# A change to a kernel

A Trainium2 kernel in Tile for eight cores. Each change is traced through the code before it is run; then its result is given, and at the end why.

## The reference

~~~python
import math
import jax, jax.numpy as jnp
from jax import lax
import numpy as np
D_MODEL = 1024
BATCH = 1
SEQ = 1024
DEPTH = 2
N_MIXERS = 2
N_META = 16
POOL_WINDOWS = (2, 4, 8, 16)
N_POOL_GROUPS = len(POOL_WINDOWS)
POOL_GC = D_MODEL // N_POOL_GROUPS
HEAD_DIM = 64
N_HEADS = D_MODEL // (2 * HEAD_DIM)
V_DIM = 2 * HEAD_DIM
Q_BLOCK = 128
N_BUCKETS = 32
MAX_DISTANCE = 128
D_FF = ((8 * D_MODEL + 3 * 256 - 1) // (3 * 256)) * 256
N_POOL_LAYERS = (DEPTH + 1) // 2
N_ATTN_LAYERS = DEPTH // 2
RMS_EPS = 1e-6
NEG_INF = -1e30
kernel_name = "hybrid_pool_diffattn_swiglu"
def rms_norm(x, g):
    xf = x.astype(jnp.float32)
    y = xf * lax.rsqrt(jnp.mean(xf * xf, axis=-1, keepdims=True) + RMS_EPS)
    return (y * g.astype(jnp.float32)).astype(x.dtype)
def pool_mixer(h, w_groups, scale):
    B, L, D = h.shape
    hf = h.astype(jnp.float32)
    c0 = jnp.concatenate([jnp.zeros((B, 1, D), jnp.float32), jnp.cumsum(hf, axis=1)], axis=1)
    t = jnp.arange(L)
    outs = []
    for g, w in enumerate(POOL_WINDOWS):
        sl = slice(g * POOL_GC, (g + 1) * POOL_GC)
        cg = c0[:, :, sl]
        lead = jnp.concatenate([jnp.zeros((B, w - 1, POOL_GC), jnp.float32), cg[:, : L + 1 - w]], axis=1)
        cnt = jnp.minimum(t + 1, w).astype(jnp.float32)[None, :, None]
        pooled = (cg[:, 1:] - lead) / cnt - hf[:, :, sl]
        outs.append(pooled.astype(h.dtype) @ w_groups[g])
    return jnp.concatenate(outs, axis=-1) * scale
def t5_causal_bucket(rel):
    n = jnp.maximum(rel, 0)
    max_exact = N_BUCKETS // 2
    nf = jnp.maximum(n, max_exact).astype(jnp.float32)
    large = max_exact + (jnp.log(nf / max_exact) / math.log(MAX_DISTANCE / max_exact)
                         * (N_BUCKETS - max_exact)).astype(jnp.int32)
    large = jnp.minimum(large, N_BUCKETS - 1)
    return jnp.where(n < max_exact, n, large)
def diff_attention(h, w_qkv, w_o, lq1, lk1, lq2, lk2, subln_g, rel_bias, lambda_init):
    B, L, D = h.shape
    Lp = ((L + Q_BLOCK - 1) // Q_BLOCK) * Q_BLOCK
    pad = ((0, 0), (0, Lp - L), (0, 0))
    qkv = h @ w_qkv
    q, k, v = jnp.split(qkv, 3, axis=-1)
    q = jnp.pad(q, pad).reshape(B, Lp, N_HEADS, 2, HEAD_DIM).transpose(0, 2, 3, 1, 4)
    k = jnp.pad(k, pad).reshape(B, Lp, N_HEADS, 2, HEAD_DIM).transpose(0, 2, 3, 1, 4)
    v = jnp.pad(v, pad).reshape(B, Lp, N_HEADS, V_DIM).transpose(0, 2, 1, 3).astype(jnp.float32)
    lam = (jnp.exp(jnp.sum(lq1.astype(jnp.float32) * lk1.astype(jnp.float32)))
           - jnp.exp(jnp.sum(lq2.astype(jnp.float32) * lk2.astype(jnp.float32))) + lambda_init)
    scale = 1.0 / math.sqrt(HEAD_DIM)
    kpos = jnp.arange(Lp)
    def block(i):
        q0 = i * Q_BLOCK
        qb = lax.dynamic_slice_in_dim(q, q0, Q_BLOCK, axis=3)
        rel = (q0 + jnp.arange(Q_BLOCK))[:, None] - kpos[None, :]
        bias = rel_bias[t5_causal_bucket(rel)].astype(jnp.float32).transpose(2, 0, 1)
        s = jnp.einsum('bhmqd,bhmkd->bhmqk', qb, k).astype(jnp.float32) * scale + bias[None, :, None]
        s = jnp.where(rel >= 0, s, NEG_INF)
        p = jax.nn.softmax(s, axis=-1)
        a = p[:, :, 0] - lam * p[:, :, 1]
        return jnp.einsum('bhqk,bhkv->bhqv', a, v)
    o = lax.map(block, jnp.arange(Lp // Q_BLOCK))
    o = o.transpose(1, 0, 3, 2, 4).reshape(B, Lp, N_HEADS, V_DIM)[:, :L]
    o = rms_norm(o, subln_g) * (1.0 - lambda_init)
    return o.reshape(B, L, D).astype(h.dtype) @ w_o
def swiglu(h, w_gate, w_up, w_down):
    return (jax.nn.silu(h @ w_gate) * (h @ w_up)) @ w_down
def setup_float32(seed: int = 0) -> dict:
    key = jax.random.key(0)
    ks = jax.random.split(key, 20)
    f32 = jnp.float32
    nrm = lambda k, s, sc: jax.random.normal(k, s, f32) * sc
    D, F = D_MODEL, D_FF
    return {
        "x": nrm(ks[0], (BATCH, SEQ, D), 1.0),
        "meta_tokens": nrm(ks[1], (N_META, D), 1.0),
        "rel_bias": nrm(ks[2], (N_BUCKETS, N_HEADS), 0.5),
        "mix_norm_g": 1.0 + nrm(ks[3], (DEPTH, D), 0.05),
        "ffn_norm_g": 1.0 + nrm(ks[4], (DEPTH, D), 0.05),
        "pool_w": nrm(ks[5], (N_POOL_LAYERS, N_POOL_GROUPS, POOL_GC, POOL_GC), POOL_GC ** -0.5),
        "pool_scale": 1.0 + nrm(ks[6], (N_POOL_LAYERS, D), 0.1),
        "attn_w_qkv": nrm(ks[7], (N_ATTN_LAYERS, D, 3 * D), D ** -0.5),
        "attn_w_o": nrm(ks[8], (N_ATTN_LAYERS, D, D), D ** -0.5),
        "lambda_q1": nrm(ks[9], (N_ATTN_LAYERS, HEAD_DIM), 0.1),
        "lambda_k1": nrm(ks[10], (N_ATTN_LAYERS, HEAD_DIM), 0.1),
        "lambda_q2": nrm(ks[11], (N_ATTN_LAYERS, HEAD_DIM), 0.1),
        "lambda_k2": nrm(ks[12], (N_ATTN_LAYERS, HEAD_DIM), 0.1),
        "subln_g": 1.0 + nrm(ks[13], (N_ATTN_LAYERS, V_DIM), 0.05),
        "ffn_w_gate": nrm(ks[14], (DEPTH, D, F), D ** -0.5),
        "ffn_w_up": nrm(ks[15], (DEPTH, D, F), D ** -0.5),
        "ffn_w_down": nrm(ks[16], (DEPTH, F, D), F ** -0.5),
        "final_norm_g": 1.0 + nrm(ks[17], (D,), 0.05),
    }
def reference_float32(x, meta_tokens, rel_bias, mix_norm_g, ffn_norm_g, pool_w, pool_scale,
              attn_w_qkv, attn_w_o, lambda_q1, lambda_k1, lambda_q2, lambda_k2, subln_g,
              ffn_w_gate, ffn_w_up, ffn_w_down, final_norm_g):
    B = x.shape[0]
    meta = jnp.broadcast_to(meta_tokens.astype(x.dtype)[None], (B, N_META, D_MODEL))
    h = jnp.concatenate([meta, x], axis=1)
    for i in range(DEPTH):
        hn = rms_norm(h, mix_norm_g[i])
        j = i // N_MIXERS
        if i % N_MIXERS == 0:
            h = h + pool_mixer(hn, pool_w[j], pool_scale[j])
        else:
            lambda_init = 0.8 - 0.6 * math.exp(-0.3 * i)
            h = h + diff_attention(hn, attn_w_qkv[j], attn_w_o[j], lambda_q1[j], lambda_k1[j],
                                   lambda_q2[j], lambda_k2[j], subln_g[j], rel_bias, lambda_init)
        h = h + swiglu(rms_norm(h, ffn_norm_g[i]), ffn_w_gate[i], ffn_w_up[i], ffn_w_down[i])
    h = rms_norm(h, final_norm_g)
    return h[:, N_META:]
_drawn_inputs = setup_float32
def setup_float32(seed=0):
    import zlib
    import numpy as np
    out = dict(_drawn_inputs(seed))
    spreads = {}
    factors = {}
    for name, (base, spread) in spreads.items():
        noise = np.random.default_rng([zlib.crc32(name.encode()), seed]).standard_normal(out[name].shape)
        drawn = base * np.exp(spread * noise) if base else spread * noise
        out[name] = __import__('jax').numpy.asarray(drawn.astype(out[name].dtype))
    for name, factor in factors.items():
        out[name] = (out[name] * factor).astype(out[name].dtype)
    return out
def setup_inputs():
    return {k: jnp.asarray(v).astype(jnp.bfloat16) for k, v in setup_float32(0).items()}
def reference(**inputs):
    out = reference_float32(**{k: v.astype(jnp.float32) for k, v in inputs.items()})
    return jax.tree.map(lambda v: v.astype(jnp.bfloat16), out)
~~~

## The kernel

This version passes the check below. Parts that the changes do not touch are left out, as marked.

~~~python
import math
from contextlib import ExitStack
import ml_dtypes
import numpy as np
import concourse.bass as bass
from concourse import mybir
from concourse.libnrt import ArmIdentity
from concourse.replica_groups import get_dma_mask_from_physical
BF = mybir.dt.bfloat16
F32 = mybir.dt.float32
A = mybir.AluOpType
AF = mybir.ActivationFunctionType
X = mybir.AxisListType.X
POOL = mybir.EngineType.Pool
GROUP = [list(range(8))]
WINDOWS = (2, 4, 8, 16)
D, FH, KT = 1024, 1408, 8
NF = FH // 128
EPS = 1e-6
LN_EXP = "natural_log_exp_and_others"
LAMBDA_INIT = 0.8 - 0.6 * math.exp(-0.3)
def input_shard_spec():
    return {}
def _bf(a):
    return np.ascontiguousarray(a).astype(ml_dtypes.bfloat16)
def _band_main():
    m = np.zeros((128, 5, 128), np.float32)
    k = np.arange(128)[:, None]
    n = np.arange(128)[None, :]
    for w, win in enumerate(WINDOWS):
        d = n - k
        m[:, w, :] = np.where((d >= 0) & (d < win), 1.0 / win, 0.0) - (d == 0)
    m[:, 4, :] = np.eye(128)
    return _bf(m.reshape(128, 640))
def _band_halo():
    out = np.zeros((8, 48, 5, 260), np.float32)
    for r in range(8):
        for half, owner in ((0, r), (1, r ^ 1)):
            base = half * 130
            halo = {}
            if owner == 0:
                for j in range(16):
                    halo[j - 16] = 32 + j
            else:
                for j in range(16):
                    halo[j - 16] = half * 16 + j
# ... lines 47 to 56 left out
            for c in range(2):
                out[r, 32 + 2 * owner + c, 4, base + 128 + c] = 1.0
    return _bf(out.reshape(8, 48, 1300))
def _bucket(rel):
    n = np.maximum(rel, 0)
    nf = np.maximum(n, 16).astype(np.float32)
    large = 16 + (np.log(nf / np.float32(16)) / np.float32(math.log(8.0)) * np.float32(16)).astype(np.int32)
    return np.where(n < 16, n, np.minimum(large, 31))
def _bias_onehot():
    m = np.zeros((33, 512), np.float32)
    for z in range(512):
        rel = 319 - z
        if rel < 0:
            m[32, z] = -1e30
        else:
            m[_bucket(np.array(rel)), z] += 1.0
            m[31, z] -= 1.0
    return _bf(m)
def _pieces(lo, hi):
    while lo < hi:
        e = min(hi, (lo // 512 + 1) * 512)
        yield lo, e
        lo = e
def kernel(tc, ins, outs):
# ... lines 81 to 85 left out
    class Ordered:
        def __init__(self, eng):
            self._eng = eng
        def __getattr__(self, name):
            fn = getattr(self._eng, name)
            def call(*a, **k):
                return tc.keep_in_program_order(fn(*a, **k))
            return call
    VE, AC, GP, SP = Ordered(nc.vector), Ordered(nc.scalar), Ordered(nc.gpsimd), Ordered(nc.sync)
    def mm(*a, **k):
        return tc.keep_in_program_order(nc.tensor.matmul(*a, **k))
    def act_set(name):
        tc.keep_in_program_order(nc.scalar.preload_act_table_set(name))
    def touch(dst, src):
        GP.tensor_copy(dst, src)
    nc.scalar.preload_act_table_set(LN_EXP)
    pid = nc.sync.partition_id()
    half = pid % 2
# ... lines 104 to 114 left out
    dram = es.enter_context(tc.tile_pool(name="dramp", bufs=1, space=bass.MemoryType.DRAM))
    hall = shared.tile([128, KT, 1040], BF, name="hall")
    recv = shared.tile([128, KT, 130], BF, name="recv")
    rall = shared.tile([128, 1040], F32, name="rall")
    oall = [shared.tile([128, 8, 64], BF, name=f"oall{h}") for h in range(2)]
    p0 = tc.sbuf_pool(name="p0", bufs=1)
    P0 = p0.__enter__()
    xo = P0.tile([128, D], BF, name="xo")
    xp = P0.tile([128, D], BF, name="xp")
    xh = P0.tile([128, D], BF, name="xh")
    wz = const.tile([128, 512], BF, name="wz")
    GP.memset(wz[:], 0.0)
    VE.memset(xh[:], 0.0)
    band = const.tile([128, 5, 128], BF, name="band")
    halo = P0.tile([128, 5, 260], BF, name="halo")
    VE.memset(halo[:], 0.0)
    gv = const.tile([41, 128], BF, name="gv")
    pw = P0.tile([128, 4, 2, 256], BF, name="pw")
# ... lines 133 to 146 left out
    def wtile(name, shape, tag):
        return wpool.tile(shape, BF, name=name, tag=tag)
    CH = ((0, 256), (256, 640), (640, 1024), (1024, 1408))
# ... lines 150 to 163 left out
    relb = const.tile([33, 1], BF, name="relb")
    VE.memset(relb[:], 1.0)
    SP.dma_start(out=relb[0:32, :], in_=ins["rel_bias"][:, bass.ds(pid, 1)])
    anti = const.tile([128, 128], BF, name="anti")
    SP.dma_start(out=anti[:], in_=anti_d[:, :])
    oh = const.tile([33, 512], BF, name="oh")
    SP.dma_start(out=oh[:], in_=oh_d[:, :])
    lam4 = const.tile([128, 4, 64], BF, name="lam4")
    for i, nme in enumerate(("lambda_q1", "lambda_k1", "lambda_q2", "lambda_k2")):
        SP.dma_start(out=lam4[:, i, :], in_=bass.AP(ins[nme], 0, [[0, 128], [1, 64]]))
    gfin = const.tile([128, 512], BF, name="gfin")
    SP.dma_start(out=wo, in_=ins["attn_w_o"][0].rearrange("(k p) f -> p k f", p=128))
    ones = const.tile([128, 128], BF, name="ones")
    VE.memset(ones[:], 1.0)
    ident2 = const.tile([128, 128], BF, name="ident2")
    epsc = const.tile([128, 1], F32, name="epsc")
    VE.memset(epsc[:], EPS)
    lnh = const.tile([128, 1], F32, name="lnh")
    VE.memset(lnh[:], math.log(0.5))
    gT = const.tile([128, 41], F32, name="gT")
    def fold(t):
        for w in (4, 2, 1):
            VE.tensor_tensor(t[:, 0:w, :], t[:, 0:w, :], t[:, w:2 * w, :], A.add)
    def rstd_of(out, ss, n, bias=0.0):
        AC.activation(out, ss, AF.Ln, scale=1.0 / n, bias=epsc[:])
        AC.activation(out, out, AF.Exp, scale=-0.5, bias=bias)
    h1 = const.tile([128, KT, 260], BF, name="h1")
    h2 = const.tile([128, KT, 130], BF, name="h2")
    rs3 = const.tile([128, 2, 64], F32, name="rs3")
    neglam = const.tile([128, 1], F32, name="neglam")
    tb = const.tile([128, 320], BF, name="tb")
    gsub = const.tile([128, 1], F32, name="gsub")
    ps0 = tc.psum_pool(name="ps0", bufs=8)
    PS = ps0.__enter__()
    def bank(name="bk"):
        return PS.tile([128, 512], F32, name=name, tag="bk")
    pwm = bank("pwm")
    for i in range(9):
        mm(pwm[:], wz[:, 0:128], wz[:], start=True, stop=True, skip_group_check=True)
    ss = P0.tile([128, 3], F32, name="ss")
    junk = P0.tile([128, D], BF, name="junk")
    sq = const.tile([128, KT, 260], BF, name="sq")
# ... lines 206 to 209 left out
    rs = P0.tile([128, 3], F32, name="rs")
    rstd_of(rs[:], ss[:], D)
    scaled = {}
    for j, (nm, np_, bw, width) in enumerate((("o", 128, band, 128), ("p", 128, band, 128), ("h", 128, halo, 260))):
        sb = P0.tile([np_, 4, width], BF, name="sb" + nm)
        VE.tensor_scalar(sb[:], bw[:, 0:4, :], rs[0:np_, j:j + 1], None, A.mult)
        scaled[nm] = sb
    xT = P0.tile([128, KT, 260], BF, name="xT")
    pl = P0.tile([128, KT, 260], BF, name="pl")
    def mix(m, w, dst):
        c = slice(128 * m, 128 * m + 128)
        p = bank()
        mm(p[:, 0:128], xo[:, c], scaled["o"][:, w, :], start=True, stop=False, skip_group_check=True)
        mm(p[:, 130:258], xp[:, c], scaled["p"][:, w, :], start=False, stop=False, skip_group_check=True)
        mm(p[:, 0:260], xh[:, c], scaled["h"][:, w, :], start=False, stop=True, skip_group_check=True)
        if m < 3:
            VE.tensor_scalar(dst[:, m, :], p[:, 0:260], gT[:, m:m + 1], None, A.mult)
        else:
            AC.activation(dst[:, m, :], p[:, 0:260], AF.Copy, scale=gT[:, m:m + 1])
    banks = [bank() for _ in range(KT)]
    for src, c0 in ((xo, 0), (xp, 130)):
        for m in range(KT):
# ... lines 232 to 235 left out
    pt = PS.tile([128, 1024], BF, name="ptb", tag="bk")
    tc.keep_in_program_order(nc.tensor.transpose(pt[:, 0:41], gv[:, :], ident[0:41, 0:41]))
    VE.tensor_copy(gT[:], pt[:, 0:41])
    VE.tensor_scalar(gsub[:], gT[:, 40:41], 1.0 - LAMBDA_INIT, None, A.mult)
    VE.tensor_scalar(ident2[:], ident, 2.0, None, A.mult)
    ssq = bank("ssq")
    P1p = None
    hg = const.tile([128, KT, 260], BF, name="hg")
    def poolw(m):
        g, mm_ = m // 2, m % 2
        p = bank()
        for k in range(2):
            mm(p[:, 0:260], pw[:, g, k, 128 * mm_:128 * mm_ + 128], pl[:, 2 * g + k, :], start=(k == 0), stop=(k == 1))
        VE.scalar_tensor_tensor(h1[:, m, :], p[:, 0:260], gT[:, 32 + m:33 + m], xT[:, m, :], A.mult, A.add)
        if m in (2, 5, 7):
            VE.tensor_scalar(hg[:, m, :], h1[:, m, :], gT[:, 16 + m:17 + m], None, A.mult)
        else:
            AC.activation(hg[:, m, :], h1[:, m, :], AF.Copy, scale=gT[:, 16 + m:17 + m])
        GP.tensor_tensor(sq[:, m, :], h1[:, m, :], h1[:, m, :], A.mult)
    for step in ("m0", "m1", "m2", "m3", "m4", "m5", "w0", "w1", "m6", "m7", "w2", "w3", "w4", "w5", "w6", "w7"):
        m = int(step[1])
        if step[0] == "m":
            mix(m, m // 2, pl)
        else:
            poolw(m)
    p0.__exit__(None, None, None)
    P1p = tc.sbuf_pool(name="p1", bufs=1, reuse_waits="tile")
    P1 = P1p.__enter__()
    rst = P1.tile([128, 260], F32, name="rst")
    act = P1.tile([128, NF, 260], BF, name="act")
    def gated(f, pg, pu):
        gs = P1.tile([128, 260], F32, name="gs", bufs=2)
        us = P1.tile([128, 260], F32, name="us", bufs=2)
        VE.tensor_tensor(gs[:], pg[:, 0:260], rst[:], A.mult)
        VE.tensor_tensor(us[:], pu[:, 0:260], rst[:], A.mult)
        th = P1.tile([128, 260], F32, name="th", bufs=2)
        AC.activation(th[:], gs[:], AF.Tanh, scale=0.5)
        a1 = P1.tile([128, 260], F32, name="a1", bufs=2)
        VE.scalar_tensor_tensor(a1[:], th[:], 1.0, gs[:], A.add, A.mult)
        VE.tensor_tensor(act[:, f, :], a1[:], us[:], A.mult)
    prev = None
    for f in range(NF):
        pg, pu = bank("pg"), bank("pu")
        for t, p in ((g0, pg), (u0, pu)):
            for k in range(KT):
                mm(p[:, 0:260], t[:, k, 128 * f:128 * f + 128], hg[:, k, :], start=(k == 0), stop=(k == KT - 1))
            if f == 1 and t is g0:
                fold(sq)
                mm(ssq[:, 0:260], ones[:], sq[:, 0, :], start=True, stop=True)
                rstd_of(rst[:], ssq[:, 0:260], D)
                act_set("exp_and_others")
        if f:
            gated(f - 1, *prev)
        prev = (pg, pu)
    gated(NF - 1, *prev)
    bl = bank("bl")
    mm(bl[0:1, :], relb[:], oh[:], start=True, stop=True)
    brow = const.tile([1, 512], BF, name="brow")
    VE.tensor_copy(brow[:], bl[0:1, :])
    bdr = dram.tile([1, 512], BF, name="bdr")
# ... lines 296 to 299 left out
    lp = const.tile([128, 2, 64], F32, name="lp")
    VE.tensor_tensor(lp[:, 0, :], lam4[:, 0, :], lam4[:, 1, :], A.mult)
    VE.tensor_tensor(lp[:, 1, :], lam4[:, 2, :], lam4[:, 3, :], A.mult)
    ls = const.tile([128, 2], F32, name="ls")
# ... lines 304 to 306 left out
    VE.tensor_scalar(neglam[:], neglam[:], -LAMBDA_INIT, None, A.add)
    act_set(LN_EXP)
    part = P1.tile([128, KT, 130], BF, name="part")
    own = P1.tile([128, KT, 130], F32, name="own")
    sq2 = sq[:, :, 0:130]
    h2g = P1.tile([128, KT, 130], BF, name="h2g")
    rst2 = const.tile([128, 130], F32, name="rst2")
    PIECES = ((0, 2), (2, 4), (4, 6), (6, 7), (7, 8))
    NP = len(PIECES)
    with tc.collective(replica_groups=GROUP, shared_outs=[hall[:], recv[:], rall[:], oall[0][:], oall[1][:]], sems=2 * NP + 7) as cc:
        def down(m):
            p = bank()
            for f in range(NF):
                mm(p[:, 0:260], d0[:, f, 128 * m:128 * m + 128], act[:, f, :], start=(f == 0), stop=(f == NF - 1))
            AC.activation(part[:, m, :], p[:, 130:260], AF.Copy, scale=0.5)
            VE.scalar_tensor_tensor(own[:, m, :], p[:, 0:130], 0.5, h1[:, m, 0:130], A.mult, A.add)
        def pair_send(js):
            for arm in tc.SwitchCoreId([POOL], n=128):
                pa = pa_of[arm.logical ^ 1]
                for j in js:
                    a, b = PIECES[j]
                    cc.remote_dma(recv[:, a:b, :], part[:, a:b, :], remote_sem=cc.sems[j], pid=pa.pnc, routing_id=pa.rid, dma_engine_mask=0xFFFF)
            for j in js:
                a, b = PIECES[j]
                cc.wait_inc(cc.sems[j], 16, acquire=[recv[:, a:b, :]])
        def residual(j):
            a, b = PIECES[j]
            VE.tensor_tensor(h2[:, a:b, :], own[:, a:b, :], recv[:, a:b, :], A.add)
            AC.activation(sq2[:, a:b, :], h2[:, a:b, :], AF.Square)
            for m in range(a, b):
                VE.tensor_scalar(h2g[:, m, :], h2[:, m, :], gT[:, 8 + m:9 + m], None, A.mult)
        def gather(j):
            a, b = PIECES[j]
            inc = cc.remote_dma_broadcast_einops(hall[:, a:b, :].rearrange("p k (r f) -> p k r f", r=8), h2g[:, a:b, :], remote_sem=cc.sems[NP + j], repeat="R p k f -> S p k R f")
            cc.wait_inc(cc.sems[NP + j], inc, acquire=[hall[:, a:b, :]])
# ... lines 342 to 355 left out
        for j in (2, 3, 4):
            gather(j)
        P1p.__exit__(None, None, None)
        ps0.__exit__(None, None, None)
        P2p = tc.sbuf_pool(name="p2", bufs=1, reuse_waits="tile")
        P2 = P2p.__enter__()
        qT = P2.tile([128, 1024], BF, name="qT")
        kT = P2.tile([128, 1040], BF, name="kT")
        v = P2.tile([128, 8, 128], BF, name="v")
        hm = P2.tile([128, KT, 16], BF, name="hm")
        vE = P2.tile([128, 4, 128], BF, name="vE")
        vL = P2.tile([128, 128], BF, name="vL")
        rcol = P2.tile([128, 9], F32, name="rcol")
        prs = wtile("prs", [128, 6, 1152], "wC")
        for i in range(6):
            GP.memset(prs[:, i, :], 0.0)
        psa = tc.psum_pool(name="psa", bufs=1, reuse_waits="tile")
        PA = psa.__enter__()
        pkt = PA.tile([128, 1024], F32, name="s", bufs=2)
        pqt = PA.tile([128, 1024], F32, name="s", bufs=2)
        pk = [pqt[:, 0:512], pkt[:, 0:512]]
        pq = [pqt[:, 512:1024], pkt[:, 512:1024]]
        pv = [PA.tile([128, 4, 128], F32, name="pt", bufs=2) for i in range(2)]
        pm = PA.tile([128, 4, 128], F32, name="po", bufs=2)[:].rearrange("p a b -> p (a b)")
        px = PA.tile([128, 4, 128], F32, name="po", bufs=2)[:].rearrange("p a b -> p (a b)")
        ra = rall[:].rearrange("p (r f) -> p r f", r=8)
        def qk(k, i, t, c):
            ha = hall[:, k, :].rearrange("p (r f) -> p r f", r=8)
            mm(t[i], wqkv[:, k, c:c + 128], ha[:, 4 * i:4 * i + 4, 0:128], start=(k == 0), stop=(k == KT - 1))
        def vv(k):
            ha = hall[:, k, :].rearrange("p (r f) -> p r f", r=8)
            for r in range(8):
                mm(pv[r // 4][:, r % 4, :], ha[:, r, 0:128], wqkv[:, k, 256:384], start=(k == 0 and r % 4 == 0), stop=(k == KT - 1), skip_group_check=True)
        def qkv(k):
            for t, c in ((pk, 128), (pq, 0)):
                for i in (1, 0):
                    qk(k, i, t, c)
            vv(k)
# ... lines 394 to 401 left out
        rj = P2.tile([128, 128], F32, name="rj")
# ... lines 403 to 405 left out
        def pad_q(a, b):
            for mp in range(2):
                VE.tensor_copy(qz[64 * mp:64 * mp + 64, mp, a:b], qT[64 * mp:64 * mp + 64, a:b])
# ... lines 409 to 422 left out
        def scaled_evac(src, dst, i, sc):
            VE.scalar_tensor_tensor(dst[:, 512 * i:512 * i + 512].rearrange("p (r f) -> p r f", r=4), src[i].rearrange("p (r f) -> p r f", r=4), sc, ra[:, 4 * i:4 * i + 4, 0:128], A.mult, A.mult)
# ... lines 425 to 433 left out
        def v_evac(*rs):
            for r in rs:
                AC.activation(v[:, r, :], pv[r // 4][:, r % 4, :], AF.Copy, scale=rcol[:, r:r + 1])
        v_evac(0, 1, 2, 3, 4)
        def wload(name, src, cols, tag, trig, t=None, lo=0, hi=FH):
            t = wtile(name, [128, KT, FH], tag) if t is None else t
            vw = src[1].rearrange("(k p) f -> p k f", p=128)
            touch(t[0:1, 0, lo:lo + 1], trig)
            for a in range(lo, hi, 352):
                SP.dma_start(out=t[:, :, a:a + 352], in_=vw[:, :, cols + a:cols + a + 352])
            return t
        def wloadd(name, r0, tag, trig):
            t = wtile(name, [128, NF, D], tag)
            vw = wd[1].rearrange("(k p) f -> p k f", p=128)
            touch(t[0:1, 0, 0:1], trig)
            for a, b in ((0, 3), (3, 6), (6, 9), (9, 11)):
                SP.dma_start(out=t[:, a:b, :], in_=vw[:, r0 + a:r0 + b, :])
            return t
        trig = rall[0:1, 0:1]
        g1 = [wload("g1a", wg, 0, "wD", trig), None]
        u1 = [wload("u1a", wu, 0, "wE", trig), None]
        g1[1] = wload("g1b", wg, FH, "wA", trig, hi=704)
        osend = [P2.tile([128, 8, 64], BF, name=f"osend{h}") for h in range(2)]
        seq = ((0, 2), (0, 3), (0, 1), (0, 0), (1, 3), (1, 2), (1, 1), (1, 0))
        sc, Pd, ats, pos = {}, {}, {}, {}
        def keys(i):
            return 256 * i[1] + 192 + 64 * i[0]
        def blocks(i):
            n = keys(i)
            return [128 * b for b in range(2 * i[1] + 2)] + ([n - 64] if i[0] else [])
        def score(i, mp):
            n = keys(i)
            t = 512 * i[0] + 128 * i[1]
            rows = slice(0, 128)
            q = qz[:, mp, t:t + 128]
            if i == seq[0]:
                rows = slice(64 * mp, 64 * mp + 64)
                q = qT[rows, t:t + 128]
            s = PA.tile([128, 1024], F32, name="s", bufs=2)
            split = n == 1024
            if split:
                if mp == 0:
                    pos["x"] = PA.tile([128, 4, 128], F32, name="pt", bufs=2)
                sm = pos["x"][:, mp, 0:16]
            else:
                sm = s[:, n:n + 16]
            for a, b in _pieces(0, n if split else n + 16):
                e = min(b, n)
                if a < e:
                    mm(s[:, a:e], q, kT[rows, a:e], start=True, stop=False, skip_group_check=True)
                if b > n:
                    mm(sm, q, kT[rows, 1024:1040], start=(a == n), stop=False, skip_group_check=True)
            if split:
                mm(sm, q, kT[rows, 1024:1040], start=(mp == 0), stop=False, skip_group_check=True)
            o = 320 - n
            for a, b in _pieces(max(0, n - 304), n):
                mm(s[:, a:b], anti[:], tb[:, o + a:o + b], start=False, stop=True, skip_group_check=True)
            if i[1] == 0:
                o = 112 - 64 * i[0]
                mm(sm, anti[:], tb[:, o:o + 16], start=False, stop=True, skip_group_check=True)
            nm = P2.tile([128, 1], F32, name="nm", bufs=4)
            if split:
                nm2 = P2.tile([128, 1], F32, name="nm2", bufs=2)
                VE.tensor_reduce(nm2[:], sm, X, A.max, negate=True)
                VE.tensor_reduce(nm[:], s[:, 0:n], X, A.max, negate=True)
                VE.tensor_tensor(nm[:], nm[:], nm2[:], A.min)
            else:
                VE.tensor_reduce(nm[:], s[:, 0:n + 16], X, A.max, negate=True)
            sc[i, mp] = (s, sm, nm, split)
        def probs(i, mp):
            n = keys(i)
            s, sm, nm, split = sc.pop((i, mp))
            pr = prs[:, (2 * seq.index(i) + mp) % 6, :]
            l = P2.tile([128, 1], F32, name="l", bufs=6)
            if split:
                l2 = P2.tile([128, 1], F32, name="l2", bufs=2)
                AC.activation(pr[:, n:n + 16], sm, AF.Exp, bias=nm[:], accum_out=l2[:])
                AC.activation(pr[:, 0:n], s[:, 0:n], AF.Exp, bias=nm[:], accum_out=l[:])
                GP.tensor_tensor(l[:], l[:], l2[:], A.add)
            else:
                AC.activation(pr[:, 0:n + 16], s[:, 0:n + 16], AF.Exp, bias=nm[:], accum_out=l[:])
            Pd[i, mp] = (pr, l)
        def norm(i, mp):
            pr, l = Pd[i, mp]
            r = P2.tile([128, 1], F32, name="r", bufs=4)
            VE.reciprocal(r[:], l[:])
            d = P2.tile([128, 128], BF, name="d", bufs=6)
            eng = VE if i == seq[-1] else GP
            if mp == 0:
                eng.tensor_scalar(d[:], ident, r[:], None, A.mult)
            else:
                eng.tensor_scalar(d[:], ident, r[:], neglam[:], A.mult, A.mult)
            Pd[i, mp] = (pr, d)
        def transpose(i, g):
            cols = blocks(i)[4 * g:4 * g + 4]
            w = len(cols)
            if not w:
                return
            if g == 0:
                ats[i] = P2.tile([128, 9, 128], BF, name="at", bufs=3)
            at = ats[i]
            pt = PA.tile([128, 4, 128], F32, name="pt", bufs=2)
            for n, c in enumerate(cols):
                for mp in range(2):
                    pr, d = Pd[i, mp]
                    mm(pt[:, n, :], pr[:, c:c + 128], d[:], start=(mp == 0), stop=(mp == 1), skip_group_check=True)
            if g or i == seq[-1]:
                VE.tensor_copy(at[:, 4 * g:4 * g + w, :], pt[:, 0:w, :])
            else:
                AC.activation(at[:, 0:w, :], pt[:, 0:w, :], AF.Copy)
        def values(i):
            at = ats.pop(i)
            h, j = i
            po = pos[h][:, j, :]
            nb = len(blocks(i))
            for b in range(nb):
                lhs = v[:, b, :] if b < nb - 1 else (vL[:] if h else vE[:, j, :])
                mm(po, lhs, at[:, b, :], start=(b == 0), stop=(b == nb - 1), skip_group_check=True)
        def new_po(h):
            pos[h] = PA.tile([128, 4, 128], F32, name="po", bufs=2)
        osqs = {}
        def square(h):
            osqs[h] = osq = P2.tile([128, 4, 128], BF, name="osq")
            AC.activation(osq[:], pos[h][:], AF.Square)
        def rms(h):
            pss = PA.tile([128, 4, 128], F32, name="pt", bufs=2)
            mm(pss[:], ones[:], osqs[h][:], start=True, stop=True, skip_group_check=True)
            ors = P2.tile([128, 4, 128], F32, name="ors")
            return (lambda: AC.activation(ors[:], pss[:], AF.Ln, scale=1.0 / 128, bias=epsc[:]),
                    lambda: AC.activation(ors[:], ors[:], AF.Exp, scale=-0.5),
                    lambda: VE.scalar_tensor_tensor(osend[h][:].rearrange("p r f -> p (r f)"), pos[h][:].rearrange("p a b -> p (a b)"), gsub[:], ors[:].rearrange("p a b -> p (a b)"), A.mult, A.mult))
        def exchange(h):
            sem = cc.sems[2 * NP + 1 + h]
            inc = cc.remote_dma_broadcast_einops(oall[h][:], osend[h][:], remote_sem=sem, rearrange="R p S f -> S p R f")
            cc.wait_inc(sem, inc, acquire=[oall[h][:]])
        def warm(n, tag="pt"):
            t = PA.tile([128, 4, 128], F32, name=tag, bufs=2)[:].rearrange("p a b -> p (a b)")
            for _ in range(n):
                mm(t, wz[:, 0:128], wz[:], start=True, stop=True, skip_group_check=True)
        h1f = h1[:].rearrange("p a b -> p (a b)")
        h3 = h1f[:, 0:1024].rearrange("p (h k t) -> p h k t", h=2, k=KT)
        h3g = h1f[:, 1024:2048].rearrange("p (h k t) -> p h k t", h=2, k=KT)
        sq3 = sq[:].rearrange("p a b -> p (a b)")[:, 0:1024].rearrange("p (h k t) -> p h k t", h=2, k=KT)
        def project(h, p, m0, m1):
            for m in range(m0, m1):
                for a in range(8):
                    mm(p[:, m - m0, :], wo[:, a, 128 * m:128 * m + 128], oall[h][:, a, :], start=(a == 0 and m == m0), stop=(a == 7), skip_group_check=True)
            w = m1 - m0
            VE.tensor_tensor(h3[:, h, m0:m1, :], p, h2[:, m0:m1, 64 * h:64 * h + 64], A.add)
            VE.tensor_tensor(h3g[:, h, m0:m1, :], h3[:, h, m0:m1, :], gT[:, 24 + m0:24 + m1].rearrange("p (m o) -> p m o", o=1).to_broadcast([128, w, 64]), A.mult)
            AC.activation(sq3[:, h, m0:m1, :], h3[:, h, m0:m1, :], AF.Square)
        def fold3(h):
            t = sq3[:, h]
            for w in (4, 2, 1):
                VE.tensor_tensor(t[:, 0:w, :], t[:, 0:w, :], t[:, w:2 * w, :], A.add)
        def rstd3(h, p, folded=False):
            if not folded:
                fold3(h)
            mm(p, ones[:], sq3[:, h, 0, :], start=True, stop=True, skip_group_check=True)
            rstd_of(rs3[:, h, :], p, D)
        def gate_up(h, pg, pu, f0, fs, which="gu"):
            for c, ws, p in (("g", g1, pg), ("u", u1, pu)):
                if c not in which:
                    continue
                for f in fs:
                    t, ff = ws[f // NF], f % NF
                    for k in range(KT):
                        rhs = h3g[:, :, k, :] if h is None else h3g[:, h, k, :]
                        out = p[:, f - f0, :]
                        if h is None:
                            out = out.rearrange("p (h t) -> p h t", h=2)
                        mm(out, t[:, k, 128 * ff:128 * ff + 128], rhs, start=(f == f0 and k == 0), stop=(k == KT - 1), skip_group_check=True)
        E2, E3, E1, E0, L3, L2, L1, L0 = seq
        for j, i in enumerate(seq[:4]):
            score(i, 0)
            if j >= 1:
                norm(seq[j - 1], 1)
            if j >= 2:
                transpose(seq[j - 2], 0)
            probs(i, 0)
            if j == 0:
                pad_q(384, 512)
            score(i, 1)
            norm(i, 0)
            if j < 2:
                warm((3, 6)[j], "po" if j == 0 else "pt")
            probs(i, 1)
            if j == 0:
                v_evac(5, 6, 7)
            if j == 1:
                pad_q(0, 256)
                pad_q(512, 1024)
                GP.tensor_copy(vE[0:64, :, :], v[0:64, :, :].rearrange("p (j o) f -> p j o f", o=2)[:, :, 1, :])
            if j >= 2:
                transpose(seq[j - 2], 1)
            if j == 3:
                new_po(0)
                values(E2)
        score(L3, 0)
        norm(E0, 1)
        transpose(E1, 0)
        values(E3)
        probs(L3, 0)
        score(L3, 1)
        norm(L3, 0)
        transpose(E0, 0)
        values(E1)
        probs(L3, 1)
        score(L2, 0)
        norm(L3, 1)
        values(E0)
        square(0)
        probs(L2, 0)
        score(L2, 1)
        norm(L2, 0)
        lnE, expE, outE = rms(0)
        lnE()
        expE()
        outE()
        exchange(0)
        transpose(L3, 0)
        probs(L2, 1)
        transpose(L3, 1)
        transpose(L3, 2)
        score(L1, 0)
        norm(L2, 1)
        wload("g1b", wg, FH, "wA", osend[0][0:1, 0, 0:1], t=g1[1], lo=704)
        new_po(1)
        probs(L1, 0)
        values(L3)
        score(L1, 1)
        norm(L1, 0)
        transpose(L2, 0)
        probs(L1, 1)
        transpose(L2, 1)
        score(L0, 0)
        norm(L1, 1)
        probs(L0, 0)
        values(L2)
        po3 = PA.tile([128, 4, 128], F32, name="po", bufs=2)[:].rearrange("p a b -> p (a b)")
        halves = [po3[:, c:c + 256].rearrange("p (m t) -> p m t", m=4) for c in (0, 256)]
        project(0, halves[0], 0, 4)
        score(L0, 1)
        norm(L0, 0)
        transpose(L1, 0)
        probs(L0, 1)
        transpose(L1, 1)
        norm(L0, 1)
        project(0, halves[1], 4, 8)
        transpose(L0, 0)
        values(L1)
        def banks64():
            t = PA.tile([128, 1024], F32, name="s", bufs=2)
            return [t[:, c:c + 512].rearrange("p (f t) -> p f t", t=64) for c in (0, 512)]
        c1 = banks64()
        gate_up(0, c1[0], c1[1], 0, range(2), "g")
        values(L0)
        square(1)
        gate_up(0, c1[0], c1[1], 0, range(2, 4), "g")
        lnL, expL, outL = rms(1)
        lnL()
        expL()
        outL()
        rstd3(0, po3[:, 0:64])
        exchange(1)
        trig = osend[1][0:1, 0, 0:1]
        u1[1] = wload("u1b", wu, FH, "wB", trig)
        d1 = [wloadd("d1a", 0, "wC", trig), None]
        gate_up(0, c1[0], c1[1], 0, range(4, 8), "g")
        gate_up(0, c1[0], c1[1], 0, range(8), "u")
        act_set("exp_and_others")
        P2p.__exit__(None, None, None)
        trig = oall[1][0:1, 0, 0:1]
        P3p = tc.sbuf_pool(name="p3", bufs=1, reuse_waits="tile")
        P3 = P3p.__enter__()
        touch(gfin[0:1, 0:1], trig)
        for ct in range(2):
            SP.dma_start(out=gfin[64 * ct:64 * ct + 64, :], in_=bass.AP(ins["final_norm_g"], 512 * ct, [[0, 64], [1, 512]]))
        pair = P3.tile([128, 128], F32, name="pair")
        act1 = P3.tile([128, 2, 2 * NF, 64], BF, name="act1")
        def gated(pg, pu, h, f0, nf):
            w = 128 if h is None else 64
            r = rs3[:].rearrange("p h t -> p (h t)") if h is None else rs3[:, h, :]
            rb = r.rearrange("p (o f) -> p o f", o=1).to_broadcast([128, nf, w])
            gs, us, th = [P3.tile([128, 512], F32, name=n, bufs=2)[:, 0:nf * w].rearrange("p (f t) -> p f t", f=nf) for n in ("gs3", "us3", "th3")]
            VE.tensor_tensor(gs, pg[:, 0:nf, :], rb, A.mult)
            VE.tensor_tensor(us, pu[:, 0:nf, :], rb, A.mult)
            AC.activation(th, gs, AF.Tanh, scale=0.5)
            VE.scalar_tensor_tensor(th, th, 1.0, gs, A.add, A.mult)
            if h is None:
                VE.tensor_tensor(act1[:, :, f0:f0 + nf, :].rearrange("p h f t -> p f h t"), th.rearrange("p f (h t) -> p f h t", h=2), us.rearrange("p f (h t) -> p f h t", h=2), A.mult)
            else:
                VE.tensor_tensor(act1[:, h, f0:f0 + nf, :], th, us, A.mult)
        for m0 in (0, 4):
            project(1, PA.tile([128, 4, 128], F32, name="pt", bufs=2)[:].rearrange("p a b -> p (a b)")[:, 0:256].rearrange("p (m t) -> p m t", m=4), m0, m0 + 4)
        d1[1] = wloadd("d1b", NF, "wF", trig)
        c2 = banks64()
        gate_up(0, c2[0], c2[1], 8, range(8, 11))
        fold3(1)
        gated(c1[0], c1[1], 0, 0, 8)
        gated(c2[0], c2[1], 0, 8, 3)
        act_set(LN_EXP)
        rstd3(1, PA.tile([128, 4, 128], F32, name="po", bufs=2)[:, 0, 0:64], folded=True)
        act_set("exp_and_others")
        psa.__exit__(None, None, None)
        ps3 = tc.psum_pool(name="ps3", bufs=1, reuse_waits="tile")
        PB = ps3.__enter__()
        py0 = PB.tile([128, 512], F32, name="py", bufs=2)
        ss3 = PB.tile([128, 512], F32, name="ss3")
        PB.tile([128, 512], F32, name="spare")
        def pair_of(w):
            return [PB.tile([128, 512], F32, name="pb", bufs=4)[:].rearrange("p (f t) -> p f t", t=w) for _ in range(2)]
        for ct in range(2):
            VE.tensor_tensor(pair[:, 64 * ct:64 * ct + 64], ident[:, 0:64], ident[:, 64:128], A.add)
        for h, f0, nf in ((1, 0, 8), (1, 8, 3), (None, 11, 4), (None, 15, 4), (None, 19, 3)):
            pg, pu = pair_of(64 if h else 128)
            gate_up(h, pg, pu, f0, range(f0, f0 + nf))
            gated(pg, pu, h, f0, nf)
        act_set(LN_EXP)
        fs = P3.tile([128, 3], F32, name="fs")
        ft = P3.tile([128, 2], F32, name="ft")
        jk = P3.tile([128, 512], BF, name="jk")
        yr = P3.tile([128, 2, 512], BF, name="yr")
        ys = P3.tile([128, 2, 512], BF, name="ys")
        def finish(hf, cols):
            for n, c in enumerate(cols):
                mm(ss3[:, 256 + hf:257 + hf], pair[:], fs[:, c:c + 1], start=(n == 0), stop=(n == len(cols) - 1), skip_group_check=True)
            AC.activation(ft[:, hf:hf + 1], ss3[:, 256 + hf:257 + hf], AF.Ln, scale=1.0 / (4 * D), bias=epsc[:])
            AC.activation(ft[:, hf:hf + 1], ft[:, hf:hf + 1], AF.Exp, scale=-0.5, bias=lnh[:])
            VE.tensor_scalar(ys[:, hf, :], yr[:, hf, :], ft[:, hf:hf + 1], None, A.mult)
        for n, (hf, c0, w) in enumerate(((0, 0, 512), (1, 0, 256), (1, 256, 256))):
            py = py0 if n == 0 else PB.tile([128, 512], F32, name="py", bufs=2)
            for m in range(w // 128):
                for ct in range(2):
                    mm(py[64 * ct:64 * ct + 64, 128 * m:128 * m + 128], h3[:, hf, 4 * ct + c0 // 128 + m, :], ident2[:], start=(m == 0), stop=False, skip_group_check=True)
            for f in range(2 * NF):
                for ct in range(2):
                    c = 512 * ct + c0
                    mm(py[64 * ct:64 * ct + 64, 0:w], act1[:, hf, f, :], d1[f // NF][:, f % NF, c:c + w], start=False, stop=(f == 2 * NF - 1), skip_group_check=True)
                if n == 1 and f == 10:
                    finish(0, (0,))
            AC.activation(jk[:, 0:w], py[:, 0:w], AF.Square, accum_out=fs[:, n:n + 1])
            VE.tensor_tensor(yr[:, hf, c0:c0 + w], py[:, 0:w], gfin[:, c0:c0 + w], A.mult)
        finish(1, (1, 2))
        fin = cc.sems[2 * NP + 3:2 * NP + 7]
        for arm in tc.SwitchCoreId([POOL], n=128):
            r = arm.logical % 8
            pa = pa_of[arm.logical - r]
            sends = ((hall[:, r, 0:512], ys[:, 0, :]), (hall[:, r, 512:768], yr[:, 1, 0:256]), (hall[:, r, 768:1024], yr[:, 1, 256:512]), (rall[:, r:r + 1], ft[:, 1:2]))
            for n, (dst, src) in enumerate(sends):
                if r:
                    cc.remote_dma(dst, src, remote_sem=fin[n], pid=pa.pnc, routing_id=pa.rid, dma_engine_mask=get_dma_mask_from_physical(arm.pa.phys, pa.phys))
                else:
                    arrivals = sum(get_dma_mask_from_physical(pa_of[arm.logical + q].phys, pa.phys).bit_count() for q in range(1, 8))
                    acq = (hall[:, 1:8, 0:512], hall[:, 1:8, 512:768], hall[:, 1:8, 768:1024], rall[:, 1:8])[n]
                    cc.wait_inc(fin[n], arrivals, acquire=[acq])
        ov = outs[0][0].rearrange("(r h p) (c f) -> h c p r f", h=2, p=64, c=2)
        def store(hf, lo, hi, src):
            for ct in range(2):
                SP.dma_start(out=ov[hf, ct, :, lo:hi, :], in_=src[64 * ct:64 * ct + 64])
        with tc.If(pid == 0):
            store(0, 0, 1, ys[:, 0:1, :])
            store(0, 1, 8, hall[:, 1:8, 0:512])
        for r in range(1, 8):
            row = hall[:, r, 512:1024]
            if r in (4, 7):
                AC.activation(row, row, AF.Copy, scale=rall[:, r:r + 1])
            else:
                VE.tensor_scalar(row, row, rall[:, r:r + 1], None, A.mult)
        with tc.If(pid == 0):
            store(1, 0, 1, ys[:, 1:2, :])
            store(1, 1, 3, hall[:, 1:3, 512:1024])
            store(1, 3, 8, hall[:, 3:8, 512:1024])
    ps3.__exit__(None, None, None)
    P3p.__exit__(None, None, None)
    es.close()
~~~

## The check

Each version is built for the chip and then run in the instruction-level simulator with its race detector on. The run must end, and the outputs must be finite and agree with the reference within bounds. A version can fail by a data race, a semaphore race, a deadlock, NaN or inf, wrong values, a read of memory that it has not written, or a refusal by the build. The simulator fills memory that was never written with NaN and refuses most reads of bytes that still belong to an earlier tile. Tile gives a tile its slot at its first write; tiles of one tag take their slots in the order in which the code first writes them, while other ready work may be reordered; a deadlock over slots is found when the kernel is built.

## Change 1, to the kernel above

~~~diff
--- before.py
+++ after.py
@@ -556,7 +556,7 @@
             osqs[h] = osq = P2.tile([128, 4, 128], BF, name="osq")
             AC.activation(osq[:], pos[h][:], AF.Square)
         def rms(h):
-            pss = PA.tile([128, 4, 128], F32, name="pt", bufs=2)
+            pss = PA.tile([128, 4, 128], F32, name="pt" if h else "po", bufs=2)
             mm(pss[:], ones[:], osqs[h][:], start=True, stop=True, skip_group_check=True)
             ors = P2.tile([128, 4, 128], F32, name="ors")
             return (lambda: AC.activation(ors[:], pss[:], AF.Ln, scale=1.0 / 128, bias=epsc[:]),
@@ -578,6 +578,7 @@
             for m in range(m0, m1):
                 for a in range(8):
                     mm(p[:, m - m0, :], wo[:, a, 128 * m:128 * m + 128], oall[h][:, a, :], start=(a == 0 and m == m0), stop=(a == 7), skip_group_check=True)
+        def residual3(h, p, m0, m1):
             w = m1 - m0
             VE.tensor_tensor(h3[:, h, m0:m1, :], p, h2[:, m0:m1, 64 * h:64 * h + 64], A.add)
             VE.tensor_tensor(h3g[:, h, m0:m1, :], h3[:, h, m0:m1, :], gT[:, 24 + m0:24 + m1].rearrange("p (m o) -> p m o", o=1).to_broadcast([128, w, 64]), A.mult)
@@ -666,40 +667,48 @@
         transpose(L2, 0)
         probs(L1, 1)
         transpose(L2, 1)
+        def bank(tag):
+            return PA.tile([128, 4, 128], F32, name=tag, bufs=2)[:].rearrange("p a b -> p (a b)")
+        def half_bank(tag):
+            return bank(tag)[:, 0:256].rearrange("p (m t) -> p m t", m=4)
+        def pair_of(w):
+            t = PA.tile([128, 1024], F32, name="s", bufs=2)
+            return [t[:, c:c + 512].rearrange("p (f t) -> p f t", t=w) for c in (0, 512)]
         score(L0, 0)
         norm(L1, 1)
         probs(L0, 0)
         values(L2)
-        po3 = PA.tile([128, 4, 128], F32, name="po", bufs=2)[:].rearrange("p a b -> p (a b)")
-        halves = [po3[:, c:c + 256].rearrange("p (m t) -> p m t", m=4) for c in (0, 256)]
-        project(0, halves[0], 0, 4)
         score(L0, 1)
         norm(L0, 0)
+        w0 = half_bank("po")
+        project(0, w0, 0, 4)
         transpose(L1, 0)
         probs(L0, 1)
         transpose(L1, 1)
         norm(L0, 1)
-        project(0, halves[1], 4, 8)
+        residual3(0, w0, 0, 4)
+        w1 = half_bank("pt")
+        project(0, w1, 4, 8)
         transpose(L0, 0)
+        residual3(0, w1, 4, 8)
+        fold3(0)
         values(L1)
-        def banks64():
-            t = PA.tile([128, 1024], F32, name="s", bufs=2)
-            return [t[:, c:c + 512].rearrange("p (f t) -> p f t", t=64) for c in (0, 512)]
-        c1 = banks64()
-        gate_up(0, c1[0], c1[1], 0, range(2), "g")
+        c1 = pair_of(64)
+        gate_up(0, c1[0], c1[1], 0, range(1), "g")
         values(L0)
         square(1)
-        gate_up(0, c1[0], c1[1], 0, range(2, 4), "g")
+        gate_up(0, c1[0], c1[1], 0, range(1, 3), "g")
         lnL, expL, outL = rms(1)
         lnL()
         expL()
         outL()
-        rstd3(0, po3[:, 0:64])
         exchange(1)
+        ss3 = PA.tile([128, 4, 128], F32, name="po", bufs=2)[:].rearrange("p a b -> p (a b)")
+        rstd3(0, ss3[:, 0:64], folded=True)
         trig = osend[1][0:1, 0, 0:1]
         u1[1] = wload("u1b", wu, FH, "wB", trig)
         d1 = [wloadd("d1a", 0, "wC", trig), None]
-        gate_up(0, c1[0], c1[1], 0, range(4, 8), "g")
+        gate_up(0, c1[0], c1[1], 0, range(3, 8), "g")
         gate_up(0, c1[0], c1[1], 0, range(8), "u")
         act_set("exp_and_others")
         P2p.__exit__(None, None, None)
@@ -711,7 +720,7 @@
             SP.dma_start(out=gfin[64 * ct:64 * ct + 64, :], in_=bass.AP(ins["final_norm_g"], 512 * ct, [[0, 64], [1, 512]]))
         pair = P3.tile([128, 128], F32, name="pair")
         act1 = P3.tile([128, 2, 2 * NF, 64], BF, name="act1")
-        def gated(pg, pu, h, f0, nf):
+        def gate(pg, pu, h, nf):
             w = 128 if h is None else 64
             r = rs3[:].rearrange("p h t -> p (h t)") if h is None else rs3[:, h, :]
             rb = r.rearrange("p (o f) -> p o f", o=1).to_broadcast([128, nf, w])
@@ -719,36 +728,35 @@
             VE.tensor_tensor(gs, pg[:, 0:nf, :], rb, A.mult)
             VE.tensor_tensor(us, pu[:, 0:nf, :], rb, A.mult)
             AC.activation(th, gs, AF.Tanh, scale=0.5)
+            return gs, us, th
+        def gate_out(gs, us, th, h, f0, nf):
             VE.scalar_tensor_tensor(th, th, 1.0, gs, A.add, A.mult)
             if h is None:
                 VE.tensor_tensor(act1[:, :, f0:f0 + nf, :].rearrange("p h f t -> p f h t"), th.rearrange("p f (h t) -> p f h t", h=2), us.rearrange("p f (h t) -> p f h t", h=2), A.mult)
             else:
                 VE.tensor_tensor(act1[:, h, f0:f0 + nf, :], th, us, A.mult)
-        for m0 in (0, 4):
-            project(1, PA.tile([128, 4, 128], F32, name="pt", bufs=2)[:].rearrange("p a b -> p (a b)")[:, 0:256].rearrange("p (m t) -> p m t", m=4), m0, m0 + 4)
+        w2, w3 = half_bank("pt"), half_bank("pt")
+        project(1, w2, 0, 4)
+        project(1, w3, 4, 8)
         d1[1] = wloadd("d1b", NF, "wF", trig)
-        c2 = banks64()
+        e1 = gate(c1[0], c1[1], 0, 8)
+        residual3(1, w2, 0, 4)
+        residual3(1, w3, 4, 8)
+        fold3(1)
+        act_set(LN_EXP)
+        c2 = pair_of(64)
         gate_up(0, c2[0], c2[1], 8, range(8, 11))
-        fold3(1)
-        gated(c1[0], c1[1], 0, 0, 8)
-        gated(c2[0], c2[1], 0, 8, 3)
-        act_set(LN_EXP)
-        rstd3(1, PA.tile([128, 4, 128], F32, name="po", bufs=2)[:, 0, 0:64], folded=True)
+        rstd3(1, ss3[:, 64:128], folded=True)
         act_set("exp_and_others")
-        psa.__exit__(None, None, None)
-        ps3 = tc.psum_pool(name="ps3", bufs=1, reuse_waits="tile")
-        PB = ps3.__enter__()
-        py0 = PB.tile([128, 512], F32, name="py", bufs=2)
-        ss3 = PB.tile([128, 512], F32, name="ss3")
-        PB.tile([128, 512], F32, name="spare")
-        def pair_of(w):
-            return [PB.tile([128, 512], F32, name="pb", bufs=4)[:].rearrange("p (f t) -> p f t", t=w) for _ in range(2)]
+        gate_out(*e1, 0, 0, 8)
+        e2 = gate(c2[0], c2[1], 0, 3)
+        gate_out(*e2, 0, 8, 3)
         for ct in range(2):
             VE.tensor_tensor(pair[:, 64 * ct:64 * ct + 64], ident[:, 0:64], ident[:, 64:128], A.add)
         for h, f0, nf in ((1, 0, 8), (1, 8, 3), (None, 11, 4), (None, 15, 4), (None, 19, 3)):
             pg, pu = pair_of(64 if h else 128)
             gate_up(h, pg, pu, f0, range(f0, f0 + nf))
-            gated(pg, pu, h, f0, nf)
+            gate_out(*gate(pg, pu, h, nf), h, f0, nf)
         act_set(LN_EXP)
         fs = P3.tile([128, 3], F32, name="fs")
         ft = P3.tile([128, 2], F32, name="ft")
@@ -762,7 +770,7 @@
             AC.activation(ft[:, hf:hf + 1], ft[:, hf:hf + 1], AF.Exp, scale=-0.5, bias=lnh[:])
             VE.tensor_scalar(ys[:, hf, :], yr[:, hf, :], ft[:, hf:hf + 1], None, A.mult)
         for n, (hf, c0, w) in enumerate(((0, 0, 512), (1, 0, 256), (1, 256, 256))):
-            py = py0 if n == 0 else PB.tile([128, 512], F32, name="py", bufs=2)
+            py = bank("pt")
             for m in range(w // 128):
                 for ct in range(2):
                     mm(py[64 * ct:64 * ct + 64, 128 * m:128 * m + 128], h3[:, hf, 4 * ct + c0 // 128 + m, :], ident2[:], start=(m == 0), stop=False, skip_group_check=True)
@@ -804,6 +812,6 @@
             store(1, 0, 1, ys[:, 1:2, :])
             store(1, 1, 3, hall[:, 1:3, 512:1024])
             store(1, 3, 8, hall[:, 3:8, 512:1024])
-    ps3.__exit__(None, None, None)
+    psa.__exit__(None, None, None)
     P3p.__exit__(None, None, None)
     es.close()
~~~

### Trace

1. Hunks in order.
- `rms`: for h=0 the `pss` tile moves from tag `pt` to `po`; h=1 stays on `pt`.
- `project`: its VE/AC tail becomes `residual3(h, p, m0, m1)`.
- Main sequence: helpers `bank`, `half_bank`, `pair_of` appear. `po3` and `halves` become `w0` (`po`) and `w1` (`pt`). `fold3(0)` is explicit. `banks64` becomes `pair_of(64)` (`s`). The `g` ranges become 1/1-3/3-8. `ss3` becomes a `po` tile, and `rstd3(0)` moves behind `exchange(1)`.
- P3: `gated` splits into `gate` and `gate_out`. Half 1 is projected into `w2`, `w3` (`pt`). `rstd3(1)` uses `ss3[:, 64:128]`. Pool `ps3` and its tiles `py0`, `ss3`, `spare`, `pb` vanish.
- Output loop: `py = bank("pt")`.
- End: `psa.__exit__` replaces `ps3.__exit__`.

2. PSUM space. `s` is 1024 F32 = 4 KiB, two banks, two slots: 4 banks. `pt` is 2 and `po` is 2. The total is 8 of 8, and no tag is added or enlarged. `ps3` is never opened, so nothing competes with `psa` late in the kernel. Space closes.

3. Tag `po`, by hand. First writes in code order: px, pm, the j=0 `warm`, pos[0] (`values(E2)`), pss of `rms(0)`, pos[1] (`values(L3)`), w0, ss3.
- Does pss find a slot beside pos[0]? The warm tile has no reader and ends with its matmuls, long before. Yes.
- pos[1] needs pss or pos[0] back. pss is last read by `lnE()`, pos[0] by `outE()`; both are issued before `values(L3)`, and neither depends on later PE work.
- w0 takes the other of those two slots. pos[1] and w0 then coexist: two slots.
- ss3 needs w0 or pos[1] back. The reader of w0 is the first VE op of `residual3(0, w0, 0, 4)`, issued before. The last reader of pos[1], `outL()`, is also before. No `po` tile follows, so ss3 may live to the end.

4. Tag `pt`. The tail is: transpose(L1,0), transpose(L1,1), w1, transpose(L0,0), pss of `rms(1)`, w2, w3, py×3.
- blocks(L1) has 5 entries, so two groups; blocks(L0) has 3, so one.
- w1 needs the L1 group 0 evacuation, an AC copy issued before `probs(L0, 1)`. transpose(L0,0) needs the L1 group 1 evacuation on VE, before `norm(L0, 1)`.
- `rms(1)` needs w1 or L0's tile: w1's add and L0's `VE.tensor_copy` are both earlier.
- w2 and w3 need pss (read by `lnL()`) and the other slot: both released earlier.
- py n=0 and n=1 need w2 and w3, read in `residual3(1, …)`. py n=2 needs n=0's Square and `yr` multiply, issued at the end of trip 0. No cycle.
- `pos["x"]` holds one slot from `score(L3, 0)` to `probs(L3, 1)`; `rms(0)` leaving `pt` only lightens that stretch.

5. Tag `s`. score(L0,0), score(L0,1), c1, c2, then five pairs. c1 follows `probs(L0, 0)`. c2 needs score(L0,1), freed by `probs(L0, 1)`. Pair 1 needs c1, whose two readers are in `gate(c1[0], c1[1], 0, 8)`, issued before c2. Pair 2 needs c2, read by `e2`. Pairs 3 to 5 each wait for a `gate` already in VE order. Closed.

6. Engine order around half 0: could in-order queues cross?
- PE: score(L0,1), project w0, transposes of L1, project w1, transpose(L0,0), values(L1), gate_up.
- VE: norm(L0,1), two ops of residual w0, L0's copy, two ops of residual w1, three folds.
- AC: probs(L0,1), Square w0, Square w1, square(1).

The fold waits for Square w1, which waits for h3 of w1, which waits for project w1. The copy of L0 waits for transpose(L0,0), which needs `norm(L0, 1)`, earlier on VE. project waits for `oall[0]`, and `exchange(0)` precedes it without needing anything after it. No loop.

7. Same question in P3. VE: e1's two multiplies, residual w2, residual w3, fold3(1), gate_out e1, e2. AC: tanh e1, Squares, table load, Ln, Exp, table load, tanh e2. PE: project w2, w3, c2's gate_up, rstd3(1), pair 1. Ln waits for the rstd matmul, which waits for fold3(1), which waits for the Squares, all earlier on their queues. Closed.

8. Activation tables. The first `act_set("exp_and_others")` comes after `rstd3(0)`, so its Ln and Exp run under LN_EXP. tanh e1 runs under exp_and_others. `act_set(LN_EXP)` precedes `rstd3(1)`, and `act_set("exp_and_others")` precedes e2. The Trainium skill's ScalarE page says the wrong set gives wrong values without a fault. It lists tanh in exp_and_others; whether Square is in that set it does not spell out, though its 1-ULP cheap functions include square beside relu and abs, and the earlier `project` issued Square under the same set. No Ln is left under the wrong set.

9. Accumulation bits. The Trainium skill's PSUM page has a start matmul clear bits over the whole bank and written quadrants.
- w0: start only at m=m0, a=0, so m=1..3 meet clear bits and overwrite. w1 is now in another bank, starting at m=4.
- c1[0]: f=0 starts; ranges 1-3 and 3-8 keep f0=0, so no second start. c1[1] is the second bank of the tile and starts at f=0 of `u`.
- ss3: columns 0:64 start and stop; 64:128 start and stop, clearing bits but not data. finish(0) on column 256 is a single matmul. finish(1) on 257 is start, then add, with no other start in that bank between.

Could VE or AC read ss3 while PE writes it? One tile in one bank: Tile serialises a same-bank pair of engines within a tensor.

10. Shapes and names. `pair_of(64)` gives [128, 8, 64]; `pair_of(128)` gives [128, 4, 128], with nf at most 4 there. `bank` and the `ss3` tile both yield [128, 512], so `ss3[:, 256 + hf:257 + hf]` and `py[…, 0:512]` fit. `gate_out(*e1, 0, 0, 8)` matches (gs, us, th, h, f0, nf). The new `bank` rebinds the name that `down` closes over. The calls of `down` fall in left-out lines, but part feeds the sends and `ps0` is exited before the rebinding, so they must precede it. No printed use of `po3`, `halves`, `banks64`, `py0` or `gated` survives past its definition.

11. Data. `fold3(0)` sums what both residual3 calls squared, then `rstd3(0, …, folded=True)` does not fold again. `fold3(1)` likewise precedes its folded rstd3. h3g half 0 is complete before c1, and half 1 before pair 1. rs3 half 0 precedes e1, half 1 precedes pair 1's gate. gs3, us3 and th3 have two buffers; e1 is finished by `gate_out` before e2 is written.

12. Pool exit. `psa` is now closed after the collective, before `P3p`. `ps3` was also entered inside and closed outside at that same place. All readers of its tiles are issued by then.

13. Weighing. No fault was found. The riskiest new access is the long-lived `ss3` on `po`, which would block if w0 and pos[1] were both still unread. `residual3(0, w0, 0, 4)` and `outL()` before it close that. The forecast is a pass, with some doubt left for the unprinted lines.

Verdict before the run: it passes the check (chance of passing: 88 in 100).

### Result

The version passed the check.

## Why change 1 passed

A near version gave wrong values:

~~~text
AssertionError: relative error 2.241094e-01 > 2e-2
assert 0.22410941406142892 < 0.02
~~~

From that version to this one:

~~~diff
--- before.py
+++ after.py
@@ -705,5 +705,5 @@
         exchange(1)
         ss3 = PA.tile([128, 4, 128], F32, name="po", bufs=2)[:].rearrange("p a b -> p (a b)")
-        rstd3(0, ss3[:, 0:64])
+        rstd3(0, ss3[:, 0:64], folded=True)
         trig = osend[1][0:1, 0, 0:1]
         u1[1] = wload("u1b", wu, FH, "wB", trig)
@@ -747,5 +747,5 @@
         c2 = pair_of(64)
         gate_up(0, c2[0], c2[1], 8, range(8, 11))
-        rstd3(1, ss3[:, 64:128])
+        rstd3(1, ss3[:, 64:128], folded=True)
         act_set("exp_and_others")
         gate_out(*e1, 0, 0, 8)
~~~

`fold3` works in place: for w = 4, 2, 1 it adds `t[:, w:2 * w, :]` into `t[:, 0:w, :]`, so it gives the eight-block sum only on its first run. The change hoists `fold3(0)` ahead of `values(L1)` and keeps `fold3(1)` ahead of the second statistic. `rstd3` folds again unless it is told not to, and `folded=True` on both calls keeps the count at one.

In the near version those two arguments are missing, and they are its only differing lines. After one fold block 0 holds s0+…+s7, block 1 s1+s3+s5+s7, block 2 s2+s6, block 3 s3+s7, and blocks 4 to 7 are untouched. A second fold puts all of these into block 0; with equal s that is 8+4+2+2+4 = 20 parts in place of 8, or 2.5 times. `rs3` then comes out near 0.63 of its value, which scales the gate and up values of the second feed-forward. The message, `relative error 2.241094e-01 > 2e-2`, fits a finite scale error; it names no line.

In the kernel before the change, `rstd3(0, po3[:, 0:64])` had no explicit fold before it, and `rstd3(1, …, folded=True)` had one. The rule comes from the code.

On a chip. No chip run of this version is shown, and a pass in the simulator leaves that open.

The trace in hindsight. Step 11 decided it: one explicit fold per half, then `folded=True`. Step 13 nevertheless ranks `ss3` as the riskiest access.

Step 4 is false in "`rms(0)` leaving `pt` only lightens that stretch": `rms(0)` is called after `probs(L3, 1)`, where the stretch ends, so it never lay inside it.

Step 10 is false in "No printed use of `po3`, `halves`, `banks64`, `py0` or `gated` survives": the first feed-forward still defines `gated(f, pg, pu)` and calls `gated(f - 1, *prev)`; what went is the later redefinition.

Step 8's "The first `act_set("exp_and_others")` comes after `rstd3(0)`" holds only for the changed stretch: the first feed-forward already makes that call at `f == 1`, and the `act_set(LN_EXP)` before `part` is what restores the set for `rstd3(0)`.

Step 10 inferred the place of the left-out `down` calls, and step 8 the presence of Square in the set. The pass settles the slots and the rebinding of `bank` for the build and simulator.

To carry over. When a change hoists an in-place reduction out of a helper that performs it by default, check for each call that it runs exactly once, because the leftover partial sums make a second run wrong while every value stays finite.
